# A change to a kernel

A Trainium2 kernel in raw Bass. Each change is traced through the code before it is run; then its result is given, and at the end why.

## The inputs

From the reference program:

~~~python
D_MODEL = 1024
BATCH = 1
SEQ = 512
DEPTH = 2
DEC_BATCH = 1
DEC_SEQ = 32
PAST_LEN = 512
CHUNK = 64
D_PLE = 256
D_MIX = D_MODEL
LRU_WIDTH = D_MIX // 2
LRU_BLOCKS = 4
LRU_BLOCK = LRU_WIDTH // LRU_BLOCKS
CONV_W = 4
LRU_C = 8.0
RWKV_WIDTH = D_MIX - LRU_WIDTH
RWKV_HEAD = 64
RWKV_HEADS = RWKV_WIDTH // RWKV_HEAD
W_LORA = 64
A_LORA = 64
G_LORA = 128
RWKV_COLS = 3 * RWKV_WIDTH + W_LORA + A_LORA + G_LORA
IN_COLS = 2 * LRU_WIDTH + RWKV_COLS
PEER_HEADS = 8
N_KEYS = 128
N_EXPERTS = N_KEYS * N_KEYS
PEER_QDIM = 256
PEER_HALF = PEER_QDIM // 2
PEER_TOPK = 16
PEER_BLOCK = 128
EPS = 1e-6
GN_EPS = 64e-5
kernel_name = 'hymba_rglru_rwkv7_peer_stream_step'
~~~

The reference program's inputs, by name, type and shape:

~~~text
x_prompt: float32 [1, 512, 1024]
x_sample: float32 [1, 32, 1024]
p_prompt: float32 [2, 1, 512, 256]
p_sample: float32 [2, 1, 32, 256]
state_conv: float32 [2, 1, 3, 512]
state_lru: float32 [2, 1, 512]
state_shift: float32 [2, 1, 1792]
state_wkv: float32 [2, 1, 8, 64, 64]
norm1_g: float32 [2, 1024]
w_in: float32 [2, 1024, 2816]
conv_w: float32 [2, 4, 512]
conv_b: float32 [2, 512]
lru_wa: float32 [2, 4, 128, 128]
lru_ba: float32 [2, 512]
lru_wx: float32 [2, 4, 128, 128]
lru_bx: float32 [2, 512]
lru_lambda: float32 [2, 512]
rwkv_mu: float32 [2, 1792]
rwkv_w0: float32 [2, 512]
rwkv_w2: float32 [2, 64, 512]
rwkv_a0: float32 [2, 512]
rwkv_a2: float32 [2, 64, 512]
rwkv_g2: float32 [2, 128, 512]
rwkv_kk: float32 [2, 512]
rwkv_ka: float32 [2, 512]
rwkv_rk: float32 [2, 8, 64]
rwkv_ln_w: float32 [2, 512]
rwkv_ln_b: float32 [2, 512]
w_out: float32 [2, 1024, 1024]
norm2_g: float32 [2, 1024]
peer_wq: float32 [2, 1024, 2048]
peer_keys: float32 [2, 8, 2, 128, 128]
peer_u: float32 [2, 16384, 1024]
peer_v: float32 [2, 16384, 1024]
norm3_g: float32 [2, 1024]
ple_w: float32 [2, 256, 1024]
ple_gate: float32 [2, 1024, 1024]
final_g: float32 [1024]
~~~

## The kernel

This version passes the check below. Parts that the changes do not touch are left out, as marked.

~~~python
from contextlib import ExitStack
import numpy as np
import concourse.bass as bass
from concourse import mybir
F32 = mybir.dt.float32
U32 = mybir.dt.uint32
ALU = mybir.AluOpType
ACT = mybir.ActivationFunctionType
AX = mybir.AxisListType
P = 128
DEPTH, D, SEQ, DEC = 2, 1024, 512, 32
KD = D // P
T = SEQ + DEC
HALF = T // 2
LW = 512
NT = LW // P
RCOLS = 1792
ZT = 2 * NT + RCOLS // P
ZR = RCOLS // P
LEAD = 3
ZW = SEQ + DEC + 2 * LEAD
DEC0 = SEQ + LEAD
EW = DEC0 + DEC
MW = 580
MH = MW // 2
C = 64
NCH = SEQ // C
HEADS = 8
HD = 64
LEVELS = 6
QH = 16
NK = 128
PH = 8
TOPK = 16
EPS, GN_EPS = 1e-6, 64e-5
NEG = -3.0e38
IN_T, OUT_T, Q_T, PLE_T = ZT, KD, QH, KD
OUT_0, Q_0, PLE_0 = IN_T, IN_T + OUT_T, IN_T + OUT_T + Q_T
TILES = IN_T + OUT_T + Q_T + PLE_T
WK = KD + 2
SM = {}
# ... lines 42 to 47 left out
NSM = _at
CN = {}
# ... lines 50 to 54 left out
NCN = _at
SO = {"conv": (0, 12), "lru": (24, 4), "shift": (32, 14)}
NSO = 60
BLK = 128
NB = SEQ // BLK
GT = 4
GROUPS = T // GT
EC = 4
ESTEPS = NK // EC
def constants():
# ... lines 65 to 67 left out
    c[:, CN["ones"]:CN["ones"] + P] = 1.0
    c[:, CN["heads"]:CN["heads"] + P] = (i[:, None] // HD == i[None] // HD)
    c[:, CN["iota"]:CN["iota"] + P] = i[None]
    s, t = i[:, None] % C, np.arange(C)[None]
    c[:, CN["causal"]:CN["causal"] + C] = s < t
    c[:, CN["causal"] + C:CN["causal"] + P] = s <= t
# ... lines 74 to 78 left out
    r[[k * C for k in range(NCH)] + [DEC0]] = 0.0
    c[:, CN["reset"]:CN["reset"] + MW] = r[None]
    return c
def trunk(nc, x, p, small, const, mixw, wkv0, w_in, w_out, wq, keys, ut, v, wple, y, small_out, wkv_out,
          do_peer=True):
    ctx = ExitStack()
    with ctx:
        def sem(name):
            return ctx.enter_context(nc.semaphore(name))
        words = 53200
        big = ctx.enter_context(nc.sbuf_tensor("big", [P, words], F32))
        ps = ctx.enter_context(nc.psum_tensor("ps", [P, 8, 512], F32))
        top = [0]
        def take(n, at=None):
            if at is None:
                at, top[0] = top[0], top[0] + n
            assert at + n <= words, (at, n)
            return big[:, at:at + n]
        h = take(KD * T).rearrange("p (k t) -> p k t", k=KD)
        xn = take(KD * T).rearrange("p (k t) -> p k t", k=KD)
        ymix = xn
        wslot = take(2 * WK * P).rearrange("p (s k n) -> p s k n", s=2, k=WK)
        sm = take(NSM)
        cn = take(NCN)
        rms = take(T)
        sout = take(NSO)
        sp = take(40)
        epst = take(2)
        A0 = top[0]
        def const_of(name, n):
            return cn[:, CN[name]:CN[name] + n]
        def small_of(name, i, n=1):
            return sm[:, SM[name] + i:SM[name] + i + n]
        ident, ones, hones, iota = (const_of(n, P) for n in ("ident", "ones", "heads", "iota"))
        causal, reset = const_of("causal", P), const_of("reset", MW)
        eye = ident[0:C, 0:C]
        z_at = A0
        zin = take(ZT * ZW, z_at).rearrange("p (k t) -> p k t", k=ZT)
        zs_at = z_at + ZT * ZW
        zs = take(ZR * MW, zs_at).rearrange("p (k t) -> p k t", k=ZR)
        sq = take(KD * T, zs_at).rearrange("p (k t) -> p k t", k=KD)
        mw_at = zs_at + ZR * MW
        mw = take(4 * LW, mw_at).rearrange("p (w n) -> p w n", w=4)
        t_at = mw_at + 4 * LW
        TB = [take(NT * MW, t_at + i * NT * MW).rearrange("p (k t) -> p k t", k=NT) for i in range(7)]
        assert t_at + 7 * NT * MW <= words
        top[0] = z_at
        bk = take(NT * P).rearrange("p (m t) -> p m t", m=NT)
        ar = take(NT * P).rearrange("p (m t) -> p m t", m=NT)
# ... lines 128 to 139 left out
        sts = take(NT * HD).rearrange("p (m v) -> p m v", m=NT)
        o = take(NT * MW).rearrange("p (m t) -> p m t", m=NT)
        assert top[0] <= zs_at
        top[0] = A0
        qT = take(QH * T).rearrange("p (q t) -> p q t", q=QH)
        qb = take(QH * BLK).rearrange("p (q t) -> p q t", q=QH)
        kT = take(QH * NK).rearrange("p (q n) -> p q n", q=QH)
        s1 = take(2048)
        s2 = take(2048)
        e_top = top[0]
        stage = take(NK * BLK).rearrange("p (n t) -> p n t", n=NK)
        sq2 = take(KD * T, e_top).rearrange("p (k t) -> p k t", k=KD)
        oneA = take(2 * GT * P).rearrange("p (s j n) -> p s j n", s=2, j=GT)
        oneB = take(2 * GT * P).rearrange("p (s j n) -> p s j n", s=2, j=GT)
        sel = take(3 * P).rearrange("p (w t) -> p w t", w=3)
        sel_t = take(3 * P).rearrange("p (w k) -> p w k", w=3)
        tv = take(QH * TOPK).rearrange("p (q k) -> p q k", q=QH)
        ti = take(QH * TOPK).rearrange("p (q k) -> p q k", q=QH)
        tf = take(QH * TOPK).rearrange("p (q k) -> p q k", q=QH)
        bv = take(PH * TOPK).rearrange("p (q k) -> p q k", q=PH)
        bi = take(PH * TOPK).rearrange("p (q k) -> p q k", q=PH)
        ba = take(2 * PH * TOPK).rearrange("p (w q k) -> p w q k", w=2, q=PH)
        bf = take(2 * PH * TOPK).rearrange("p (w q k) -> p w q k", w=2, q=PH)
        gsum = take(PH)
        top[0] = A0
        us = [take(KD * P).rearrange("p (k n) -> p k n", k=KD) for _ in range(EC)]
        vs = [take(D) for _ in range(EC)]
        gs = [take(T) for _ in range(EC)]
        ge = [take(T) for _ in range(2)]
        wt = [take(T) for _ in range(EC)]
        assert top[0] <= e_top
        top[0] = A0
        pT = take(2 * T).rearrange("p (k t) -> p k t", k=2)
        sg = [take(T) for _ in range(2)]
        pg = [take(T) for _ in range(2)]
        sq3 = take(KD * T).rearrange("p (k t) -> p k t", k=KD)
        SQ = [sq, sq2, sq3]
        gate_d = nc.dram_tensor("gate_matrix", [P, NK, T], F32, kind="Internal").ap()
        const_in = sem("const_in")
        x_in = sem("x_in")
# ... lines 180 to 221 left out
        y_ready = sem("y_ready")
        out_free = sem("out_free")
        q_free = sem("q_free")
        qb_ready = sem("qb_ready")
        sc_done, sc_read = sem("sc_done"), sem("sc_read")
        best_ready, gexp = sem("best_ready"), sem("gexp")
        sel_ready, selT_done, selT_out = sem("sel_ready"), sem("selT_done"), sem("selT_out")
        ab_ready, gmat_done, gmat_out = sem("ab_ready"), sem("gmat_done"), sem("gmat_out")
        gate_saved = sem("gate_saved")
        u_in = [sem(f"u_in{i}") for i in range(EC)]
        v_in = [sem(f"v_in{i}") for i in range(EC)]
        g_in = [sem(f"g_in{i}") for i in range(EC)]
        hid_done = sem("hid_done")
        ge_out = sem("ge_out")
        w_ready = sem("w_ready")
        eo_done = sem("eo_done")
        eo_out = sem("eo_out")
        stage_free = sem("stage_free")
        ple_sig = sem("ple_sig")
        ple_free = sem("ple_free")
# ... lines 242 to 244 left out
        y_out_ready = sem("y_out_ready")
        waits_passed = {e.engine: sem(f"waits_passed{i}") for i, e in enumerate([nc.sync, nc.tensor, nc.vector, nc.scalar])}
        NCHUNK = NCH + 1
        NBLK = NB + 1
        def passed(eng):
            eng.sem_inc(waits_passed[eng.engine], 1)
        def halves(bank, w):
            return ps[:, bank:bank + 2, 0:w]
        def cut(ap, w):
            return ap.rearrange("p (a w) -> p a w", a=2)
        block = ctx.enter_context(nc.Block())
        @block.sync
        def _(sp_):
            sp_.dma_start(cn, const[:, :]).then_inc(const_in, 16)
            sp_.dma_start(h, x[:, :, :]).then_inc(x_in, 16)
            def weight(L, base, n, j, src, k=KD):
                sp_.wait_ge(tile_done, L * TILES + base + n + 1)
                sp_.dma_start(wslot[:, j, 0:k, :], src).then_inc(w_in_s[j], 16)
            with sp_.Fori(0, DEPTH) as L:
                sp_.wait_ge(layer_free, L + 1)
                sp_.dma_start(sm, small[L]).then_inc(small_in, 16)
                sp_.dma_start(mw, mixw[L]).then_inc(mixw_in, 16)
                with sp_.Fori(0, IN_T // 2) as g:
                    for j in range(2):
                        weight(L, 0, g * 2 + j, j, w_in[L].rearrange("(k p) n -> p k n", p=P)[:, :, bass.ds((g * 2 + j) * P, P)])
                sp_.wait_ge(lru_done, L + 1)
                sp_.wait_ge(zs_ready, L + 1)
                sp_.dma_start(sts, wkv0[L]).then_inc(wkv_in, 16)
                with sp_.Fori(0, OUT_T // 2) as g:
                    for j in range(2):
                        weight(L, OUT_0, g * 2 + j, j, w_out[L].rearrange("(k p) n -> p k n", p=P)[:, :, bass.ds((g * 2 + j) * P, P)])
                with sp_.Fori(0, Q_T // 2) as g:
                    for j in range(2):
                        weight(L, Q_0, g * 2 + j, j, wq[L].rearrange("(k p) n -> p k n", p=P)[:, :, bass.ds((g * 2 + j) * P, P)])
                if do_peer:
                    sp_.wait_ge(xn_ready, L * 3 + 2)
                    sp_.dma_start(kT, keys[L]).then_inc(keys_in, 16)
                    sp_.wait_ge(sel_ready, (L + 1) * NBLK)
                    sp_.wait_ge(sc_done, (L + 1) * NBLK)
                    sp_.wait_ge(selT_done, (L + 1) * NBLK)
                    passed(sp_)
                    with sp_.Fori(0, ESTEPS) as e:
                        for j in range(EC):
                            sp_.wait_ge(hid_done, L * NK + e * EC + j + 1)
                            sp_.dma_start(us[j], ut[L, bass.ds(e * EC + j, 1)].rearrange("a p k n -> (a p) k n")).then_inc(u_in[j], 16)
                        sp_.wait_ge(gate_saved, (L + 1) * (16 * NBLK))
                        for j in range(EC):
                            sp_.wait_ge(w_ready, L * NK + e * EC + j + 1)
                            sp_.dma_start(gs[j], gate_d[:, bass.ds(e * EC + j, 1), :].rearrange("p a t -> p (a t)")).then_inc(g_in[j], 16)
                        sp_.wait_ge(eo_done, (L * ESTEPS + e + 1) * KD)
                        for j in range(EC):
                            sp_.dma_start(vs[j], v[L].rearrange("(p n) d -> p n d", n=NK)[:, bass.ds(e * EC + j, 1), :].rearrange("p a d -> p (a d)")).then_inc(v_in[j], 16)
                sp_.wait_ge(h_ready, L * 3 + 3)
                sp_.dma_start(pT, p[L]).then_inc(p_in, 16)
                with sp_.Fori(0, PLE_T // 2) as g:
                    for j in range(2):
                        weight(L, PLE_0, g * 2 + j, j, wple[L].rearrange("(k p) n -> p k n", p=P)[:, :, bass.ds((g * 2 + j) * P, P)], WK)
            sp_.wait_ge(y_out_ready, 1)
            sp_.dma_start(y[:, :, :], xn).then_inc(y_stored, 16)
            sp_.wait_ge(y_stored, 16)
            sp_.wait_ge(stored, 16 * 3 * DEPTH)
        @block.gpsimd
        def _(pool):
            with pool.Fori(0, DEPTH) as L:
                pool.wait_ge(outs_ready, L + 1)
                pool.dma_start(small_out[L], sout).then_inc(stored, 16)
                pool.dma_start(wkv_out[L, 0], stp).then_inc(stored, 16)
                pool.dma_start(wkv_out[L, 1], sts).then_inc(stored, 16)
                if do_peer:
                    with pool.Fori(0, NBLK) as b:
                        pool.wait_ge(gate_saved, (L * NBLK + b) * 16 + 16)
                        pool.sem_inc(stage_free, 1)
        @block.tensor
        def _(pe):
            mm = nc.tensor.matmul
            pe.sem_inc(tile_done, 2)
            pe.sem_inc(hid_done, EC)
            pe.sem_inc(gmat_done, 2)
            pe.sem_inc(eo_done, KD)
            pe.wait_ge(const_in, 16)
            def norm(L, i):
                pe.wait_ge(sq_ready, L * 3 + i + 1)
                for a in range(2):
                    for k in range(KD):
                        last = mm(ps[:, a, 0:HALF], ones, SQ[i][:, k, a * HALF:(a + 1) * HALF],
                                  start=(k == 0), stop=(k == KD - 1))
                last.then_inc(sumsq, 1)
            def tile(j, slot, rhs, ks, bank, inc):
                for a in range(2):
                    for n, k in enumerate(ks):
                        last = mm(ps[:, bank + a, 0:HALF], wslot[:, slot, k, :], rhs[:, n, a * HALF:(a + 1) * HALF],
                                  start=(n == 0), stop=(n == len(ks) - 1))
                if inc:
                    last.then_inc(tile_done, 1)
            def linear(L, base, count, rhs, free):
                passed(pe)
                with pe.Fori(0, count // 2) as g:
                    for j in range(2):
                        pe.wait_ge(w_in_s[j], L * (16 * TILES // 2) + g * 16 + 16 * (base // 2) + 16)
                        pe.wait_ge(free, L * (count + 2) + g * 2 + j + 1)
                        tile(j, j, rhs, range(KD), 2 * j, True)
            def wide(lhs, rhs, n0=0):
                for n in range(NT):
                    for a in range(2):
                        last = mm(ps[:, 2 * n + a, 0:MH], lhs(n), rhs(n)[:, a * MH:(a + 1) * MH],
                                  start=True, stop=True)
                return last
            with pe.Fori(0, DEPTH) as L:
# ... lines 353 to 449 left out
                if do_peer:
                    pe.wait_ge(q_free, L * (Q_T + 2) + Q_T + 2)
                    pe.wait_ge(keys_in, L * 16 + 16)
                    def route(b, nt):
                        n = L * NBLK + b
                        pe.wait_ge(qb_ready, n + 1)
                        for q in range(QH):
                            last = mm(ps[0:nt, q // 4, q % 4 * P:(q % 4 + 1) * P], qb[:, q, 0:nt], kT[:, q, :],
                                      start=True, stop=True)
                        last.then_inc(sc_done, 1)
                        pe.wait_ge(sel_ready, n + 1)
                        passed(pe)
                        for w in range(3):
                            last = nc.tensor.transpose(ps[:, 4, w * nt:(w + 1) * nt], sel_t[0:nt, w, :], ident[0:nt, 0:nt])
                        last.then_inc(selT_done, 1)
                        with pe.Fori(0, nt // (2 * GT)) as g:
                            for s in range(2):
                                i = L * GROUPS + b * (BLK // GT) + g * 2 + s
                                pe.wait_ge(ab_ready, i + 1)
                                pe.wait_ge(gmat_out, i + 1)
                                for j in range(GT):
                                    last = mm(ps[:, 5 + s, j * P:(j + 1) * P], oneA[:, s, j, :], oneB[:, s, j, :],
                                              start=True, stop=True)
                                last.then_inc(gmat_done, 1)
                    passed(pe)
                    with pe.Fori(0, NB) as b:
                        route(b, BLK)
                    route(NB, DEC)
                    pe.wait_ge(gmat_out, (L + 1) * GROUPS + 2)
                    passed(pe)
                    with pe.Fori(0, ESTEPS) as e:
                        for j in range(EC):
                            i = L * NK + e * EC + j
                            pe.wait_ge(u_in[j], (L * ESTEPS + e + 1) * 16)
                            pe.wait_ge(ge_out, i + 1)
                            for a in range(2):
                                for k in range(KD):
                                    last = mm(ps[:, j % 2 * 2 + a, 0:HALF], us[j][:, k, :], xn[:, k, a * HALF:(a + 1) * HALF],
                                              start=(k == 0), stop=(k == KD - 1))
                            last.then_inc(hid_done, 1)
                        for m in range(KD):
                            pe.wait_ge(eo_out, (L * ESTEPS + e) * KD + m + 1)
                            for j in range(EC):
                                if m == 0:
                                    pe.wait_ge(v_in[j], (L * ESTEPS + e + 1) * 16)
                                    pe.wait_ge(w_ready, L * NK + e * EC + j + 1 + EC)
                                for a in range(2):
                                    last = mm(ps[:, 4 + m % 2 * 2 + a, 0:HALF], vs[j][:, m * P:(m + 1) * P],
                                              wt[j][:, a * HALF:(a + 1) * HALF], start=(j == 0), stop=(j == EC - 1))
                            last.then_inc(eo_done, 1)
                norm(L, 2)
                pe.wait_ge(xn_ready, L * 3 + 3)
                pe.wait_ge(p_in, L * 16 + 16)
                passed(pe)
                with pe.Fori(0, PLE_T // 2) as g:
                    for j in range(2):
                        pe.wait_ge(w_in_s[j], L * (16 * TILES // 2) + g * 16 + 16 * (PLE_0 // 2) + 16)
                        pe.wait_ge(ple_free, L * (PLE_T + 2) + g * 2 + j + 1)
                        tile(j, j, xn, range(KD), 2 * j, False)
                        tile(j, j, pT, [KD, KD + 1], 4 + 2 * j, True)
            pe.wait_ge(sq_ready, 3 * DEPTH + 1)
            for a in range(2):
                for k in range(KD):
                    last = mm(ps[:, a, 0:HALF], ones, SQ[2][:, k, a * HALF:(a + 1) * HALF],
                              start=(k == 0), stop=(k == KD - 1))
            last.then_inc(sumsq, 1)
        @block.scalar
        def _(act):
            av = nc.scalar.activation
            act.sem_inc(gmat_out, 2)
            act.sem_inc(ge_out, 2)
            act.sem_inc(stage_free, 1)
            act.wait_ge(const_in, 16)
            act.wait_ge(x_in, 16)
            def norm(n, i):
                act.wait_ge(h_ready, n)
                for k in range(KD):
                    last = av(SQ[i][:, k, :], h[:, k, :], ACT.Square)
                last.then_inc(sq_ready, 1)
                act.wait_ge(sumsq, n)
                av(cut(rms, HALF), halves(0, HALF), ACT.Sqrt, bias=epst[:, 0:1], scale=1.0 / D).then_inc(rms_ready, 1)
            def wide(dst, func, bias=None, part=slice(0, P)):
                for n in range(NT):
                    last = av(cut(dst[:, n, :], MH), halves(2 * n, MH), func,
                              **({"bias": bias(n)} if bias else {}))
                return last
            def done(L, base, n):
                act.wait_ge(tile_done, L * TILES + base + n + 3)
            with act.Fori(0, DEPTH) as L:
# ... lines 539 to 541 left out
                with act.Fori(0, IN_T // 2) as g:
                    for j in range(2):
# ... lines 544 to 546 left out
                        av(at[:, LEAD + HALF:LEAD + SEQ], ps[:, 2 * j + 1, 0:SEQ - HALF], ACT.Copy)
                        av(at[:, ZW - DEC:ZW], ps[:, 2 * j + 1, SEQ - HALF:HALF], ACT.Copy).then_inc(in_free, 1)
                act.wait_ge(lam_abs, L + 1)
                av(sp[:, 4:8], sp[:, 0:4], ACT.Exp, scale=-1.0).then_inc(lam_exp, 1)
# ... lines 551 to 577 left out
                act.wait_ge(g_done, L + 1)
                wide(TB[5], ACT.Copy).then_inc(g_out, 1)
                act.wait_ge(kk_sum, L + 1)
                wide(TB[6], ACT.Sqrt).then_inc(kk_rt, 1)
# ... lines 582 to 586 left out
                def chunk(c, col):
                    n = L * NCHUNK + c
                    av(vc[:, :, C:P], zs[:, 8:12, col], ACT.Copy).then_inc(v_ready, 1)
                    act.wait_ge(turn_done, n + 1)
                    av(bkT, ps[:, 2, :], ACT.Copy)
                    av(vz, ps[:, 3, :], ACT.Copy)
                    av(sav[64:128, :], ps[64:128, 3, :], ACT.Copy).then_inc(turn_out, 1)
                    act.wait_ge(f_done, n + 1)
                    av(fs[0:C, :], ps[0:C, 7, :], ACT.Copy).then_inc(f_out, 1)
                    for lv in range(1, LEVELS):
                        act.wait_ge(y_done, n * LEVELS + lv + 1)
                        av(ys[0:C], ps[0:C, 4, :].rearrange("p (h t) -> p h t", h=HEADS), ACT.Copy).then_inc(y_out, 1)
                    act.wait_ge(sa_done, n + 1)
                    av(sav[0:C, :], ps[0:C, 4, :], ACT.Copy).then_inc(sa_out, 1)
                    act.wait_ge(step_done, n + 1)
                    av(o[:, :, col], ps[:, 6, 0:NT * C].rearrange("p (m t) -> p m t", m=NT), ACT.Copy).then_inc(o_out, 1)
                with act.Fori(0, NCH) as c:
                    chunk(c, bass.ds(c * C, C))
                chunk(NCH, slice(DEC0, DEC0 + C))
                act.wait_ge(var_done, L + 1)
                wide(TB[6], ACT.Sqrt, lambda n: epst[:, 1:2]).then_inc(std_out, 1)
                norm(L * 3 + 2, 1)
                act.drain()
                act.sem_inc(q_free, 2)
                with act.Fori(0, Q_T // 2) as g:
                    for j in range(2):
                        done(L, Q_0, g * 2 + j)
                        at = qT[:, bass.ds(g * 2 + j, 1), :].rearrange("p a t -> p (a t)")
                        av(cut(at, HALF), halves(2 * j, HALF), ACT.Copy).then_inc(q_free, 1)
                if do_peer:
                    def route(b, nt, col):
                        n = L * NBLK + b
                        av(qb[:, :, 0:nt], qT[:, :, col], ACT.Copy).then_inc(qb_ready, 1)
                        act.wait_ge(best_ready, n + 1)
                        av(bv[0:nt], bv[0:nt], ACT.Exp).then_inc(gexp, 1)
                        act.wait_ge(selT_done, n + 1)
                        av(sel[:, :, 0:nt], ps[:, 4, 0:3 * nt].rearrange("p (w t) -> p w t", w=3), ACT.Copy).then_inc(selT_out, 1)
                        act.wait_ge(stage_free, n + 1)
                        with act.Fori(0, nt // (2 * GT)) as g:
                            for s in range(2):
                                i = L * GROUPS + b * (BLK // GT) + g * 2 + s
                                act.wait_ge(gmat_done, i + 3)
                                av(stage[:, :, bass.ds(g * 2 * GT + s * GT, GT)],
                                   ps[:, 5 + s, :].rearrange("p (j n) -> p n j", j=GT), ACT.Copy).then_inc(gmat_out, 1)
                        act.wait_ge(gmat_out, L * GROUPS + b * (BLK // GT) + nt // GT + 2)
                        act.dma_start(gate_d[:, :, col], stage[:, :, 0:nt]).then_inc(gate_saved, 16)
                    act.drain()
                    with act.Fori(0, NB) as b:
                        route(b, BLK, bass.ds(b * BLK, BLK))
                    route(NB, DEC, slice(SEQ, T))
                    with act.Fori(0, ESTEPS) as e:
                        for j in range(EC):
                            i = L * NK + e * EC + j
                            act.wait_ge(hid_done, i + 1 + EC)
                            act.wait_ge(w_ready, i + 1 + EC - 2)
                            av(cut(ge[j % 2], HALF), halves(j % 2 * 2, HALF), ACT.Gelu_apprx_tanh).then_inc(ge_out, 1)
                norm(L * 3 + 3, 2)
                with act.Fori(0, PLE_T // 2) as g:
                    for j in range(2):
                        done(L, PLE_0, g * 2 + j)
                        act.wait_ge(ple_free, L * (PLE_T + 2) + g * 2 + j + 1)
                        av(cut(sg[j], HALF), halves(2 * j, HALF), ACT.Sigmoid).then_inc(ple_sig, 1)
            norm(3 * DEPTH + 1, 2)
        @block.vector
        def _(dve):
            ts, tt, stt = nc.vector.tensor_scalar, nc.vector.tensor_tensor, nc.vector.scalar_tensor_tensor
            copy = nc.vector.tensor_copy
            dve.memset(epst[:, 0:1], EPS)
            dve.memset(epst[:, 1:2], GN_EPS)
            dve.drain()
            dve.sem_inc(layer_free, 1)
            dve.sem_inc(w_ready, EC)
            dve.sem_inc(eo_out, 2)
            dve.wait_ge(const_in, 16)
            dve.wait_ge(x_in, 16)
            def norm(n, gain, last_sem):
                dve.wait_ge(rms_ready, n)
                dve.reciprocal(rms, rms)
                dve.drain()
                for k in range(KD):
                    last = stt(xn[:, k, :], h[:, k, :], small_of(gain, k), rms, ALU.mult, ALU.mult)
                last.then_inc(last_sem, 1)
            def add_tile(k, bank):
                at = h[:, k, :].rearrange("p a t -> p (a t)") if not isinstance(k, int) else h[:, k, :]
                return tt(cut(at, HALF), halves(bank, HALF), cut(at, HALF), ALU.add)
            with dve.Fori(0, DEPTH) as L:
# ... lines 673 to 685 left out
                dve.drain()
                ts(sp[:, 12:16], sp[:, 8:12], -1.0, None, ALU.add).then_inc(lam_u, 1)
                dve.wait_ge(lam_ln, L + 1)
                passed(dve)
# ... lines 690 to 701 left out
                dve.drain()
                ts(sp[:, 32:36], sp[:, 24:28], -8.0, None, ALU.mult).then_inc(nsp_ready, 1)
                xc = TB[0]
                dve.wait_ge(in_free, L * (IN_T + 2) + 2 + NT)
# ... lines 706 to 749 left out
                tt(ymix[:, 0:NT, 0:SEQ], TB[6][:, :, 0:SEQ], zin[:, NT:2 * NT, LEAD:LEAD + SEQ], ALU.mult)
                tt(ymix[:, 0:NT, SEQ:T], TB[6][:, :, DEC0:EW], zin[:, NT:2 * NT, ZW - DEC:ZW], ALU.mult).then_inc(lru_done, 1)
                dve.drain()
                r_, k_, v_ = zs[:, 0:4, :], zs[:, 4:8, :], zs[:, 8:12, :]
# ... lines 754 to 794 left out
                def chunk(c, col, end):
# ... lines 796 to 800 left out
                    dve.drain()
                    ts(ar[:, :, 0:C], ar[:, :, 0:C], -1.0, None, ALU.mult).then_inc(tilde_ready, 1)
                    dve.wait_ge(pair_done, n + 1)
                    for b in range(2):
# ... lines 805 to 809 left out
                    def level(lv):
                        mask = cn[0:C, CN["level"] + lv * C:CN["level"] + (lv + 1) * C]
                        return tt(ml[lv % 2][0:C], amT, mask.unsqueeze(1).to_broadcast([C, HEADS, C]), ALU.mult)
# ... lines 813 to 855 left out
                dve.drain()
                ts(TB[6][:, :, :], TB[6][:, :, :], 1.0 / HD, None, ALU.mult).then_inc(oc_ready, 1)
                dve.wait_ge(std_out, L + 1)
                dve.reciprocal(TB[6][:, :, :], TB[6][:, :, :])
# ... lines 860 to 871 left out
                with dve.Fori(0, OUT_T // 2) as g:
                    for j in range(2):
                        dve.wait_ge(tile_done, L * TILES + OUT_0 + g * 2 + j + 3)
                        add_tile(bass.ds(g * 2 + j, 1), 2 * j).then_inc(out_free, 1)
                dve.wait_ge(stored, (L + 1) * 48)
                passed(dve)
# ... lines 878 to 880 left out
                if do_peer:
# ... lines 882 to 896 left out
                    def route(b, nt):
                        n = L * NBLK + b
                        dve.wait_ge(sc_done, n + 1)
                        passed(dve)
                        top16(nt, lambda q: ps[0:nt, q // 4, q % 4 * NK:(q % 4 + 1) * NK], s1, QH, NK, tv, ti.bitcast(U32))
                        copy(tf[0:nt], ti[0:nt].bitcast(U32))
                        tvs = tv[0:nt].rearrange("p (q w) k -> p q w k", w=2)
                        cand = s2[0:nt].rearrange("p (q a b) -> p q a b", q=PH, a=TOPK)
                        shape = [nt, PH, TOPK, TOPK]
                        tt(cand, tvs[:, :, 0, :].unsqueeze(3).to_broadcast(shape),
                           tvs[:, :, 1, :].unsqueeze(2).to_broadcast(shape), ALU.add)
                        dve.drain()
                        top16(nt, lambda q: s2[0:nt, q * 256:(q + 1) * 256], s1, PH, 256, bv, bi.bitcast(U32))
                        mxs = bv[0:nt, :, 0:1]
                        copy(gsum[0:nt], mxs)
                        dve.drain()
                        tt(bv[0:nt], bv[0:nt], gsum[0:nt].unsqueeze(2).to_broadcast([nt, PH, TOPK]), ALU.subtract).then_inc(best_ready, 1)
                        ts(ba[0:nt, 0].bitcast(U32), bi[0:nt].bitcast(U32), 4, None, ALU.logical_shift_right)
                        ts(ba[0:nt, 1].bitcast(U32), bi[0:nt].bitcast(U32), 15, None, ALU.bitwise_and)
                        dve.drain()
                        copy(bf[0:nt], ba[0:nt].bitcast(U32))
                        dve.drain()
                        eq = s2[0:nt].rearrange("p (q k j) -> p q k j", q=PH, k=TOPK)
                        eq3 = s2[0:nt].rearrange("p (q j) -> p q j", q=PH * TOPK)
                        tfs = tf[0:nt].rearrange("p (q w) k -> p q w k", w=2)
                        for w in range(2):
                            b3 = bf[0:nt, w].rearrange("p q k -> p (q k)").unsqueeze(2).to_broadcast([nt, PH * TOPK, TOPK])
                            i3 = iota[0:nt, 0:TOPK].unsqueeze(1).to_broadcast([nt, PH * TOPK, TOPK])
                            tt(eq3, b3, i3, ALU.is_equal)
                            dve.drain()
                            tt(eq, eq, tfs[:, :, w, :].unsqueeze(2).to_broadcast(shape), ALU.mult)
                            dve.drain()
                            nc.vector.tensor_reduce(sel_t[0:nt, 1 + w, :], eq3, AX.X, ALU.add)
                            dve.drain()
                        dve.wait_ge(gexp, n + 1)
                        nc.vector.tensor_reduce(gsum[0:nt], bv[0:nt], AX.X, ALU.add)
                        dve.drain()
                        dve.reciprocal(gsum[0:nt], gsum[0:nt])
                        dve.drain()
                        tt(sel_t[0:nt, 0, :].rearrange("p (q k) -> p q k", q=PH), bv[0:nt],
                           gsum[0:nt].unsqueeze(2).to_broadcast([nt, PH, TOPK]), ALU.mult).then_inc(sel_ready, 1)
                        dve.wait_ge(selT_out, n + 1)
                        passed(dve)
                        with dve.Fori(0, nt // (2 * GT)) as g:
                            for s in range(2):
                                i = L * GROUPS + b * (BLK // GT) + g * 2 + s
                                dve.wait_ge(gmat_done, i - 1 + 1) if False else None
                                dve.wait_ge(gmat_done, i + 1)
                                for j in range(GT):
                                    t = bass.ds(g * (2 * GT) + s * GT + j, 1)
                                    ts(oneA[:, s, j, :], iota, sel[:, 1, t], None, ALU.is_equal)
                                    last = ts(oneB[:, s, j, :], iota, sel[:, 2, t], sel[:, 0, t], ALU.is_equal, ALU.mult)
                                last.then_inc(ab_ready, 1)
                    with dve.Fori(0, NB) as b:
                        route(b, BLK)
                    route(NB, DEC)
                    with dve.Fori(0, ESTEPS) as e:
                        for j in range(EC):
                            i = L * NK + e * EC + j
                            dve.wait_ge(ge_out, i + 1 + 2)
                            dve.wait_ge(g_in[j], (L * ESTEPS + e + 1) * 16)
                            dve.wait_ge(eo_done, (L * ESTEPS + e + 1) * KD)
                            tt(wt[j], ge[j % 2], gs[j], ALU.mult).then_inc(w_ready, 1)
                        for m in range(KD):
                            dve.wait_ge(eo_done, (L * ESTEPS + e + 1) * KD + m + 1)
                            add_tile(m, 4 + m % 2 * 2).then_inc(eo_out, 1)
                dve.drain()
                dve.sem_inc(h_ready, 1)
                norm(L * 3 + 3, "n3", xn_ready)
                dve.drain()
                dve.sem_inc(ple_free, 2)
                with dve.Fori(0, PLE_T // 2) as g:
                    for j in range(2):
                        dve.wait_ge(ple_sig, L * PLE_T + g * 2 + j + 1)
                        tt(cut(pg[j], HALF), halves(4 + 2 * j, HALF), cut(sg[j], HALF), ALU.mult)
                        dve.drain()
                        at = h[:, bass.ds(g * 2 + j, 1), :].rearrange("p a t -> p (a t)")
                        tt(at, at, pg[j], ALU.add).then_inc(ple_free, 1)
                if True:
                    dve.drain()
                    dve.sem_inc(layer_free, 1)
            dve.sem_inc(h_ready, 1)
            norm(3 * DEPTH + 1, "fin", y_out_ready)
def kernel(**inputs):
# ... lines 981 to 985 left out
    for name, a in arrays.items():
        args.append(nc.dram_tensor(f"in_{name}", a.shape, mybir.dt.from_np(a.dtype), kind="ExternalInput").ap())
    for name, shape in OUTS.items():
        args.append(nc.dram_tensor(f"out_{name}", shape, F32, kind="ExternalOutput").ap())
# ... lines 990 to 992 left out
OUTS = {"y": (P, KD, T), "small": (DEPTH, P, NSO), "wkv": (DEPTH, 2, P, NT, HD)}
def lay_out(i):
    i = {k: np.asarray(a) for k, a in i.items()}
    def cols(a, axis=1):
        return np.swapaxes(a.reshape(DEPTH, -1, P), 1, 2)
# ... lines 998 to 1000 left out
    def put(name, a):
        small[:, :, SM[name]:SM[name] + a.shape[2]] = a
# ... lines 1003 to 1019 left out
    ut = i["peer_u"].reshape(DEPTH, NK, NK, KD, P).transpose(0, 2, 4, 3, 1)
# ... lines 1021 to 1027 left out
    def cols(name, w):
        at, n = SO[name]
        return so[:, :, at + n * w:at + n * w + n]
# ... lines 1031 to 1039 left out
~~~

## The check

Each version is built for the chip and then run in the instruction-level simulator with its race detector on. The run must end, and the outputs must be finite and agree with the reference within bounds. A version can fail by a data race, a semaphore race, a deadlock, NaN or inf, wrong values, a read of memory that it has not written, or a refusal by the build. The simulator fills memory that was never written with NaN and refuses most reads of bytes that still belong to an earlier tile.

## Change 1, to the kernel above

~~~diff
--- before.py
+++ after.py
@@ -3,6 +3,7 @@
 import concourse.bass as bass
 from concourse import mybir
 F32 = mybir.dt.float32
+F32R = mybir.dt.float32r
 U32 = mybir.dt.uint32
 ALU = mybir.AluOpType
 ACT = mybir.ActivationFunctionType
@@ -85,15 +86,22 @@
     with ctx:
         def sem(name):
             return ctx.enter_context(nc.semaphore(name))
-        words = 53200
-        big = ctx.enter_context(nc.sbuf_tensor("big", [P, words], F32))
+        words = 53215
+        names = []
+        RESERVED = 16512
         ps = ctx.enter_context(nc.psum_tensor("ps", [P, 8, 512], F32))
         top = [0]
-        def take(n, at=None):
+        def aligned(at):
+            return -(-at // 8) * 8
+        def take(n, at=None, kind=F32):
             if at is None:
-                at, top[0] = top[0], top[0] + n
+                at = aligned(top[0])
+                top[0] = at + n
             assert at + n <= words, (at, n)
-            return big[:, at:at + n]
+            names.append(f"m{len(names)}")
+            return nc.alloc_sbuf_tensor_at(names[-1], [P, n], kind, offset=RESERVED + 4 * at)[:, :]
+        def split(n):
+            return take(n, kind=F32R)
         h = take(KD * T).rearrange("p (k t) -> p k t", k=KD)
         xn = take(KD * T).rearrange("p (k t) -> p k t", k=KD)
         ymix = xn
@@ -104,7 +112,7 @@
         sout = take(NSO)
         sp = take(40)
         epst = take(2)
-        A0 = top[0]
+        A0 = aligned(top[0])
         def const_of(name, n):
             return cn[:, CN[name]:CN[name] + n]
         def small_of(name, i, n=1):
@@ -114,7 +122,7 @@
         eye = ident[0:C, 0:C]
         z_at = A0
         zin = take(ZT * ZW, z_at).rearrange("p (k t) -> p k t", k=ZT)
-        zs_at = z_at + ZT * ZW
+        zs_at = aligned(z_at + ZT * ZW)
         zs = take(ZR * MW, zs_at).rearrange("p (k t) -> p k t", k=ZR)
         sq = take(KD * T, zs_at).rearrange("p (k t) -> p k t", k=KD)
         mw_at = zs_at + ZR * MW
@@ -146,7 +154,7 @@
         kT = take(QH * NK).rearrange("p (q n) -> p q n", q=QH)
         s1 = take(2048)
         s2 = take(2048)
-        e_top = top[0]
+        e_top = aligned(top[0])
         stage = take(NK * BLK).rearrange("p (n t) -> p n t", n=NK)
         sq2 = take(KD * T, e_top).rearrange("p (k t) -> p k t", k=KD)
         oneA = take(2 * GT * P).rearrange("p (s j n) -> p s j n", s=2, j=GT)
@@ -162,12 +170,21 @@
         bf = take(2 * PH * TOPK).rearrange("p (w q k) -> p w q k", w=2, q=PH)
         gsum = take(PH)
         top[0] = A0
-        us = [take(KD * P).rearrange("p (k n) -> p k n", k=KD) for _ in range(EC)]
-        vs = [take(D) for _ in range(EC)]
+        xh = split(KD * T).rearrange("p (k t) -> p k t", k=KD)
+        xl = split(KD * T).rearrange("p (k t) -> p k t", k=KD)
+        uraw = [take(KD * P).rearrange("p (k n) -> p k n", k=KD) for _ in range(2)]
+        uh = [split(KD * P).rearrange("p (k n) -> p k n", k=KD) for _ in range(2)]
+        ul = [split(KD * P).rearrange("p (k n) -> p k n", k=KD) for _ in range(2)]
+        ge = [take(T) for _ in range(2)]
+        assert top[0] <= e_top
+        top[0] = e_top
         gs = [take(T) for _ in range(EC)]
-        ge = [take(T) for _ in range(2)]
-        wt = [take(T) for _ in range(EC)]
-        assert top[0] <= e_top
+        vraw = [take(D) for _ in range(2)]
+        vh = [split(D) for _ in range(EC)]
+        vl = [split(D) for _ in range(EC)]
+        wf = [take(T) for _ in range(2)]
+        wth = [split(T) for _ in range(EC)]
+        wtl = [split(T) for _ in range(EC)]
         top[0] = A0
         pT = take(2 * T).rearrange("p (k t) -> p k t", k=2)
         sg = [take(T) for _ in range(2)]
@@ -228,8 +245,12 @@
         sel_ready, selT_done, selT_out = sem("sel_ready"), sem("selT_done"), sem("selT_out")
         ab_ready, gmat_done, gmat_out = sem("ab_ready"), sem("gmat_done"), sem("gmat_out")
         gate_saved = sem("gate_saved")
-        u_in = [sem(f"u_in{i}") for i in range(EC)]
-        v_in = [sem(f"v_in{i}") for i in range(EC)]
+        u_in = [sem(f"u_in{i}") for i in range(2)]
+        v_in = [sem(f"v_in{i}") for i in range(2)]
+        xh_ready, xl_ready = sem("xh_ready"), sem("xl_ready")
+        uh_ready, ul_ready = sem("uh_ready"), sem("ul_ready")
+        vh_ready, vl_ready = sem("vh_ready"), sem("vl_ready")
+        wh_ready, wl_ready = sem("wh_ready"), sem("wl_ready")
         g_in = [sem(f"g_in{i}") for i in range(EC)]
         hid_done = sem("hid_done")
         ge_out = sem("ge_out")
@@ -284,16 +305,23 @@
                     sp_.wait_ge(selT_done, (L + 1) * NBLK)
                     passed(sp_)
                     with sp_.Fori(0, ESTEPS) as e:
-                        for j in range(EC):
-                            sp_.wait_ge(hid_done, L * NK + e * EC + j + 1)
-                            sp_.dma_start(us[j], ut[L, bass.ds(e * EC + j, 1)].rearrange("a p k n -> (a p) k n")).then_inc(u_in[j], 16)
+                        def load_u(j):
+                            sp_.wait_ge(ul_ready, L * NK + e * EC + j + 1)
+                            sp_.dma_start(uraw[j % 2], ut[L, bass.ds(e * EC + j, 1)].rearrange("a p k n -> (a p) k n")).then_inc(u_in[j % 2], 16)
+                        def load_v(j):
+                            sp_.wait_ge(vl_ready, L * NK + e * EC + j + 1)
+                            sp_.dma_start(vraw[j % 2], v[L].rearrange("(p n) d -> p n d", n=NK)[:, bass.ds(e * EC + j, 1), :].rearrange("p a d -> p (a d)")).then_inc(v_in[j % 2], 16)
+                        load_u(0)
+                        load_u(1)
                         sp_.wait_ge(gate_saved, (L + 1) * (16 * NBLK))
+                        load_v(0)
+                        load_v(1)
                         for j in range(EC):
                             sp_.wait_ge(w_ready, L * NK + e * EC + j + 1)
                             sp_.dma_start(gs[j], gate_d[:, bass.ds(e * EC + j, 1), :].rearrange("p a t -> p (a t)")).then_inc(g_in[j], 16)
-                        sp_.wait_ge(eo_done, (L * ESTEPS + e + 1) * KD)
-                        for j in range(EC):
-                            sp_.dma_start(vs[j], v[L].rearrange("(p n) d -> p n d", n=NK)[:, bass.ds(e * EC + j, 1), :].rearrange("p a d -> p (a d)")).then_inc(v_in[j], 16)
+                        for j in range(2, EC):
+                            load_u(j)
+                            load_v(j)
                 sp_.wait_ge(h_ready, L * 3 + 3)
                 sp_.dma_start(pT, p[L]).then_inc(p_in, 16)
                 with sp_.Fori(0, PLE_T // 2) as g:
@@ -305,20 +333,42 @@
             sp_.wait_ge(stored, 16 * 3 * DEPTH)
         @block.gpsimd
         def _(pool):
+            sub = nc.gpsimd.tensor_tensor
+            pool.sem_inc(ul_ready, 2)
+            pool.sem_inc(vl_ready, 2)
             with pool.Fori(0, DEPTH) as L:
                 pool.wait_ge(outs_ready, L + 1)
                 pool.dma_start(small_out[L], sout).then_inc(stored, 16)
                 pool.dma_start(wkv_out[L, 0], stp).then_inc(stored, 16)
                 pool.dma_start(wkv_out[L, 1], sts).then_inc(stored, 16)
                 if do_peer:
-                    with pool.Fori(0, NBLK) as b:
+                    with pool.Fori(0, NB) as b:
                         pool.wait_ge(gate_saved, (L * NBLK + b) * 16 + 16)
                         pool.sem_inc(stage_free, 1)
+                    pool.wait_ge(xh_ready, L + 1)
+                    sub(xl, xn, xh.bitcast(F32), ALU.subtract).then_inc(xl_ready, 1)
+                    pool.wait_ge(gate_saved, (L + 1) * (NBLK * 16))
+                    pool.sem_inc(stage_free, 1)
+                    with pool.Fori(0, ESTEPS) as e:
+                        def low_u(j):
+                            pool.wait_ge(uh_ready, L * NK + e * EC + j + 1)
+                            sub(ul[j % 2], uraw[j % 2], uh[j % 2].bitcast(F32), ALU.subtract).then_inc(ul_ready, 1)
+                        def low_v(j):
+                            pool.wait_ge(vh_ready, L * NK + e * EC + j + 1)
+                            sub(vl[j], vraw[j % 2], vh[j].bitcast(F32), ALU.subtract).then_inc(vl_ready, 1)
+                        low_u(0)
+                        low_u(1)
+                        low_v(0)
+                        low_u(2)
+                        low_v(1)
+                        low_u(3)
+                        low_v(2)
+                        low_v(3)
         @block.tensor
         def _(pe):
             mm = nc.tensor.matmul
             pe.sem_inc(tile_done, 2)
-            pe.sem_inc(hid_done, EC)
+            pe.sem_inc(hid_done, 2)
             pe.sem_inc(gmat_done, 2)
             pe.sem_inc(eo_done, KD)
             pe.wait_ge(const_in, 16)
@@ -476,26 +526,29 @@
                         route(b, BLK)
                     route(NB, DEC)
                     pe.wait_ge(gmat_out, (L + 1) * GROUPS + 2)
+                    pe.wait_ge(xl_ready, L + 1)
                     passed(pe)
                     with pe.Fori(0, ESTEPS) as e:
                         for j in range(EC):
                             i = L * NK + e * EC + j
-                            pe.wait_ge(u_in[j], (L * ESTEPS + e + 1) * 16)
+                            pe.wait_ge(ul_ready, i + 1 + 2)
                             pe.wait_ge(ge_out, i + 1)
                             for a in range(2):
                                 for k in range(KD):
-                                    last = mm(ps[:, j % 2 * 2 + a, 0:HALF], us[j][:, k, :], xn[:, k, a * HALF:(a + 1) * HALF],
-                                              start=(k == 0), stop=(k == KD - 1))
+                                    for w, (lhs, rhs) in enumerate([(uh, xh), (uh, xl), (ul, xh)]):
+                                        last = mm(ps[:, j % 2 * 2 + a, 0:HALF], lhs[j % 2][:, k, :], rhs[:, k, a * HALF:(a + 1) * HALF],
+                                                  start=(k + w == 0), stop=(k == KD - 1 and w == 2))
                             last.then_inc(hid_done, 1)
                         for m in range(KD):
                             pe.wait_ge(eo_out, (L * ESTEPS + e) * KD + m + 1)
                             for j in range(EC):
                                 if m == 0:
-                                    pe.wait_ge(v_in[j], (L * ESTEPS + e + 1) * 16)
-                                    pe.wait_ge(w_ready, L * NK + e * EC + j + 1 + EC)
+                                    pe.wait_ge(vl_ready, L * NK + e * EC + j + 1 + 2)
+                                    pe.wait_ge(wl_ready, L * NK + e * EC + j + 1)
                                 for a in range(2):
-                                    last = mm(ps[:, 4 + m % 2 * 2 + a, 0:HALF], vs[j][:, m * P:(m + 1) * P],
-                                              wt[j][:, a * HALF:(a + 1) * HALF], start=(j == 0), stop=(j == EC - 1))
+                                    for w, (lhs, rhs) in enumerate([(vh, wth), (vh, wtl), (vl, wth)]):
+                                        last = mm(ps[:, 4 + m % 2 * 2 + a, 0:HALF], lhs[j][:, m * P:(m + 1) * P],
+                                                  rhs[j][:, a * HALF:(a + 1) * HALF], start=(j + w == 0), stop=(j == EC - 1 and w == 2))
                             last.then_inc(eo_done, 1)
                 norm(L, 2)
                 pe.wait_ge(xn_ready, L * 3 + 3)
@@ -617,6 +670,9 @@
                     def route(b, nt, col):
                         n = L * NBLK + b
                         av(qb[:, :, 0:nt], qT[:, :, col], ACT.Copy).then_inc(qb_ready, 1)
+                        if nt < BLK:
+                            act.drain()
+                            av(xh, xn, ACT.Copy).then_inc(xh_ready, 1)
                         act.wait_ge(best_ready, n + 1)
                         av(bv[0:nt], bv[0:nt], ACT.Exp).then_inc(gexp, 1)
                         act.wait_ge(selT_done, n + 1)
@@ -635,11 +691,33 @@
                         route(b, BLK, bass.ds(b * BLK, BLK))
                     route(NB, DEC, slice(SEQ, T))
                     with act.Fori(0, ESTEPS) as e:
-                        for j in range(EC):
+                        def high_u(j):
                             i = L * NK + e * EC + j
-                            act.wait_ge(hid_done, i + 1 + EC)
+                            act.wait_ge(u_in[j % 2], L * (8 * NK) + e * (8 * EC) + 16 * (j // 2) + 16)
+                            act.wait_ge(hid_done, i + 1)
+                            av(uh[j % 2], uraw[j % 2], ACT.Copy).then_inc(uh_ready, 1)
+                        def gelu(j):
+                            i = L * NK + e * EC + j
+                            act.wait_ge(hid_done, i + 1 + 2)
                             act.wait_ge(w_ready, i + 1 + EC - 2)
                             av(cut(ge[j % 2], HALF), halves(j % 2 * 2, HALF), ACT.Gelu_apprx_tanh).then_inc(ge_out, 1)
+                        def high_w(j):
+                            i = L * NK + e * EC + j
+                            act.wait_ge(eo_done, (L * ESTEPS + e + 1) * KD)
+                            act.wait_ge(w_ready, i + 1 + EC)
+                            av(wth[j], wf[j % 2], ACT.Copy).then_inc(wh_ready, 1)
+                        high_u(0)
+                        high_u(1)
+                        gelu(0)
+                        high_u(2)
+                        gelu(1)
+                        high_w(0)
+                        high_u(3)
+                        gelu(2)
+                        high_w(1)
+                        gelu(3)
+                        high_w(2)
+                        high_w(3)
                 norm(L * 3 + 3, 2)
                 with act.Fori(0, PLE_T // 2) as g:
                     for j in range(2):
@@ -951,12 +1029,32 @@
                         route(b, BLK)
                     route(NB, DEC)
                     with dve.Fori(0, ESTEPS) as e:
-                        for j in range(EC):
+                        def high_v(j):
+                            dve.wait_ge(v_in[j % 2], L * (8 * NK) + e * (8 * EC) + 16 * (j // 2) + 16)
+                            dve.wait_ge(eo_done, (L * ESTEPS + e + 1) * KD)
+                            passed(dve)
+                            copy(vh[j], vraw[j % 2]).then_inc(vh_ready, 1)
+                        def weigh(j):
                             i = L * NK + e * EC + j
+                            dve.drain()
                             dve.wait_ge(ge_out, i + 1 + 2)
                             dve.wait_ge(g_in[j], (L * ESTEPS + e + 1) * 16)
-                            dve.wait_ge(eo_done, (L * ESTEPS + e + 1) * KD)
-                            tt(wt[j], ge[j % 2], gs[j], ALU.mult).then_inc(w_ready, 1)
+                            tt(wf[j % 2], ge[j % 2], gs[j], ALU.mult).then_inc(w_ready, 1)
+                        def low_w(j):
+                            dve.wait_ge(wh_ready, L * NK + e * EC + j + 1)
+                            tt(wtl[j], wf[j % 2], wth[j].bitcast(F32), ALU.subtract).then_inc(wl_ready, 1)
+                        high_v(0)
+                        high_v(1)
+                        weigh(0)
+                        high_v(2)
+                        weigh(1)
+                        low_w(0)
+                        high_v(3)
+                        weigh(2)
+                        low_w(1)
+                        weigh(3)
+                        low_w(2)
+                        low_w(3)
                         for m in range(KD):
                             dve.wait_ge(eo_done, (L * ESTEPS + e + 1) * KD + m + 1)
                             add_tile(m, 4 + m % 2 * 2).then_inc(eo_out, 1)
~~~

### Trace

1. Hunks in order.
- `F32R` is added. `big` goes away; `take` now places named tensors at `RESERVED + 4 * at`, 32-byte aligned, and `split` makes F32R ones.
- `A0`, `zs_at` and `e_top` are aligned.
- Peer buffers: `us`, `vs`, `wt` become `uraw/uh/ul`, `vraw/vh/vl`, `wf/wth/wtl`, plus `xh/xl`. A second group starts at `e_top`.
- Semaphores: `u_in` and `v_in` shrink to two each; eight `*_ready` are new; the `hid_done` seed drops from 4 to 2.
- Sync: new load order. Pool: subtractions, and the last `stage_free` moves. PE: three products per k or j. ACT: `xh`, `high_u`, `gelu`, `high_w`. DVE: `high_v`, `weigh`, `low_w`.

2. Does the space fit? 16512 + 4*53215 = 229372 bytes, under 224 KiB = 229376. The largest map is A0 + 12104 + 8120 + 2048 + 16240. `NSM` and `NCN` are left out, so A0 cannot be formed. The old assert bounded A0 + 38508 by 53200. Alignment adds at most 7 words at each padded point, and only those before A0 and at `zs_at` count; the limit grew by 15. Nothing printed shows an overflow.

3. Peer map, words from A0. Old: qT 0-8704, qb -10752, kT -12800, s1 -14848, s2 -16896. New: xh 0-4352, xl -8704, uraw -10752, uh -12800, ul -14848, ge -15936. The assert against `e_top` (16896) holds.
From `e_top`: gs 0-2176, vraw -4224, vh -8320, vl -12416, wf -13504, wth -15680, wtl -17856. Old: stage 0-16384, oneA -17408, oneB -18432. So `wtl` reaches into oneA and oneB, which needs following; `sel` at 18432 is untouched.

4. Is `xh` written while qT is still needed? qT is read only by `av(qb[:, :, 0:nt], qT[:, :, col], ACT.Copy)`. In `route(NB, ...)` that last read precedes `act.drain()`, then `av(xh, xn, ACT.Copy)`. The drain closes the overlap. xn reached ACT through `xn_ready`, PE and `tile_done`. Pool writes `xl` after `xh_ready`, hence after the same drain. PE waits `xl_ready` before its loop.

5. Could the moved `stage_free` starve ACT? ACT waits n+1, so block 4 of L=0 needs 5: one seed plus four Pool increments, all before Pool waits `xh_ready`. `xh` is issued before that stage wait anyway. For L=1, block 0 needs 6: seed plus five. No cycle here.

6. Early writes over routing buffers. `load_u(0)` follows sync's `sc_done` and `selT_done` waits of (L+1)*5, so PE has read qb and kT. ACT writes uh after `selT_done`. Pool's ul follows `uh_ready`, and the sel_ready-selT_done chain puts DVE's s1 use before it. `ge` over s2 follows likewise. `load_v(0)` and gs stand behind `wait_ge(gate_saved, (L + 1) * (16 * NBLK))`, so stage is stored. `wtl` follows `wh_ready` from ACT, which has waited every `gmat_done`; PE has therefore finished with oneA and oneB.

7. u pipeline. Load i needs `ul_ready` i+1 against seed 2: i=0 needs 1, i=1 needs 2, i=2 needs 3, so `low_u(0)` is complete and both uraw readers (ACT, Pool) are past. The `u_in` count per layer and slot is 64*16 = 1024 = 8*NK; per e it is 32 = 8*EC. For e=5, j=3: 160+16+16 = 192, the twelfth load of slot 1. Last of L=0: 992+32 = 1024.
`high_u(i)` waits `hid_done` i+1, seed 2, so hidden tile i-2 has left `uh[j%2]`. Pool's own reading of that slot ended before load i was issued. `ul` is covered through `uh_ready`.

8. Hidden banks. PE waits `ul_ready` i+3 (low i complete) and `ge_out` i+1 with seed 2 (gelu i-2 complete), so banks 0-1 or 2-3 are free. Start is `k + w == 0`, one product only per bank, so the later 23 accumulate; the Trainium skill's PSUM page ties the clear to a single first matmul per bank. Gelu waits `hid_done` i+3 and `w_ready` i+3, seed 4, thus `weigh(i-2)` has released `ge[j%2]`.

9. v pipeline. Load i needs `vl_ready` i+1, seed 2, so `low_v(i-2)` is complete and DVE's copy before it. `high_v` waits `eo_done` (L*32+e+1)*8, seed 8: e=0 passes on the seed, e=1 needs eight real ones, so PE has left `vh[j]`. `vl[j]` follows `vh_ready`. Dropping sync's `eo_done` wait is harmless, since PE never reads `vraw`.

10. Weights. `weigh(2)` overwrites `wf[0]`: `low_w(0)` precedes it on DVE and waited `wh_ready`, so ACT's read is over, and `weigh` begins with `dve.drain()`. `weigh(3)` follows `low_w(1)` alike; next e's `weigh(0)` follows `low_w(2)`. `low_w` reading `wf` right after its own engine's write is ordered by w_ready-ACT-wh_ready. gs[j] is reloaded only at `w_ready` i+1, meaning weigh i-4 completed. `wth` waits for the old `eo_done`; PE's `wl_ready` has no seed and wants i+1, exactly `low_w(i)`.

11. Is there a cycle over queue order? Trip e: sync issues u0, u1, v0, v1, gs, u2, v2, u3, v3. DVE `high_v(2)` sits before `weigh(1)` and needs v2, which needs u2's slot (`low_u(0)`) and `low_v(0)`. Pool runs u0, u1, v0 first, and vh0 needs no ACT work. ACT `high_u(2)` needs hidden 0, which needs `ge_out` from the previous trip. `high_w(0)` needs `weigh(0)`, which needs gelu 0 and g_in. `high_v(3)` needs v3: `low_u(1)` and `low_v(1)`, whose Pool predecessor `low_u(2)` needs `high_u(2)`, issued before `high_w(0)`. `weigh(2)` needs gelu 2, after `high_u(3)`. `low_w(1)` needs `high_w(1)`, before gelu 3. `high_w(2)` needs `weigh(2)`. Every edge points backwards; the next e's u0 needs only `low_u(2)`.

12. Legality. Pool touches SBUF only. F32R outputs come from ACT, DVE and Pool, and subtractions read through `bitcast(F32)`. Matmul operands are F32R on both sides, 272 columns per bank. What F32R rounding does to a value, and whether the builder accepts overlapping fixed placements, the Trainium skill does not say; the high plus low form stays close for any sensible rounding.

13. Layer end. `h_ready` L*3+3 follows the last eo additions, hence PE's last read of xh, xl, vh, wth; pT, sg and sq3 over them follow that. xn is rewritten after `xl_ready` passed through PE.

14. Weighing: no fault stands. The riskiest access is `xh` over live qT, closed by `act.drain()` after the last qb copy; next is `wtl` over oneA, closed by `wh_ready` behind `gmat_done`. Remaining doubt lies in F32R rules and fixed placement in the builder. The forecast is that the version passes.

Verdict before the run: it passes the check (chance of passing: 75 in 100).

### Result

The version passed the check.

## Why change 1 passed

A near version was refused by the build:

~~~text
AssertionError: SBUF tensor m5_54 offset=52016 not aligned to 32
  line 1083, in kernel: trunk(nc, *args)
  line 107, in trunk: rms = take(T)
  line 98, in take: return nc.alloc_sbuf_tensor_at(names[-1], [P, n], kind, offset=4 * at)[:, :]
~~~

From that version to this one:

~~~diff
--- before.py
+++ after.py
@@ -87,14 +87,18 @@
         def sem(name):
             return ctx.enter_context(nc.semaphore(name))
-        words = 53200
+        words = 53215
         names = []
+        RESERVED = 16512
         ps = ctx.enter_context(nc.psum_tensor("ps", [P, 8, 512], F32))
         top = [0]
+        def aligned(at):
+            return -(-at // 8) * 8
         def take(n, at=None, kind=F32):
             if at is None:
-                at, top[0] = top[0], top[0] + n
+                at = aligned(top[0])
+                top[0] = at + n
             assert at + n <= words, (at, n)
             names.append(f"m{len(names)}")
-            return nc.alloc_sbuf_tensor_at(names[-1], [P, n], kind, offset=4 * at)[:, :]
+            return nc.alloc_sbuf_tensor_at(names[-1], [P, n], kind, offset=RESERVED + 4 * at)[:, :]
         def split(n):
             return take(n, kind=F32R)
@@ -109,5 +113,5 @@
         sp = take(40)
         epst = take(2)
-        A0 = top[0]
+        A0 = aligned(top[0])
         def const_of(name, n):
             return cn[:, CN[name]:CN[name] + n]
@@ -119,5 +123,5 @@
         z_at = A0
         zin = take(ZT * ZW, z_at).rearrange("p (k t) -> p k t", k=ZT)
-        zs_at = z_at + ZT * ZW
+        zs_at = aligned(z_at + ZT * ZW)
         zs = take(ZR * MW, zs_at).rearrange("p (k t) -> p k t", k=ZR)
         sq = take(KD * T, zs_at).rearrange("p (k t) -> p k t", k=KD)
@@ -151,5 +155,5 @@
         s1 = take(2048)
         s2 = take(2048)
-        e_top = top[0]
+        e_top = aligned(top[0])
         stage = take(NK * BLK).rearrange("p (n t) -> p n t", n=NK)
         sq2 = take(KD * T, e_top).rearrange("p (k t) -> p k t", k=KD)
@@ -1033,4 +1037,5 @@
                         def weigh(j):
                             i = L * NK + e * EC + j
+                            dve.drain()
                             dve.wait_ge(ge_out, i + 1 + 2)
                             dve.wait_ge(g_in[j], (L * ESTEPS + e + 1) * 16)
~~~

The near version was refused because `take` put `rms` at offset 52016, and 52016 / 32 = 1625.5. The rule, 32-byte offsets for a fixed SBUF tensor, comes from the message.

The number recounts. `h` and `xn` take 4352 words each and `wslot` 2560, which makes 11264. Since 52016 / 4 = 13004, `NSM + NCN` is 1740.

Three things keep this version legal. `aligned` rounds to 8 words, or 32 bytes. `RESERVED` is 16512 = 516 × 32. The explicit `at` path skips rounding, so `A0` and `zs_at` are rounded separately. Without the latter, 22 × 550 = 12100 words would leave `zs` 4 words off. Further steps of 8120, 2048 and 2320 are multiples of 8.

The space also holds: the old top was 13004 + 646 + 38508 = 52158 words, far below 53215 even with padding.

One reuse to watch in the schedule is `wf`. `weigh(2)` rewrites what `low_w(0)` reads on the same engine, and `dve.drain()` in `weigh` stands between them. The near version lacked it but stopped at the build, so its effect there is not run. `xh` over live `qT` is held by `act.drain()`.

The trace in hindsight. Steps 4 to 11 decided it, following each reused buffer to its drain or semaphore; recounted, they hold. Step 1 names the 32-byte rounding and lists `zs_at` as aligned, but no step tests the explicit offsets at `mw_at` and `t_at`, where the near version's rule applies too. Step 2 left the total open because `NSM` and `NCN` were left out; the near version's offset now supplies 1740. Step 4's path of `xn` to ACT rests partly on left-out lines. The pass settles for the checker step 12's doubts about F32R accuracy and overlapping fixed placements; it settles nothing for a chip.

To carry over. When one large SBUF tensor is replaced by tensors at fixed offsets, check every offset, explicit ones included, against the builder's 32-byte rule, and check that the base clears the reserved scratch.
